# A change to a kernel

A Trainium2 kernel in raw Bass. Each change is traced through the code before it is run; then its result is given, and at the end why.

## The inputs

From the reference program:

~~~python
D_MODEL = 2048
BATCH = 1
SEQ = 256
DEPTH = 1
CHUNK = 64
HEAD_DIM = 128
N_MIX_HEADS = D_MODEL // HEAD_DIM
SB_HEADS = N_MIX_HEADS // 2
RET_HEADS = N_MIX_HEADS - SB_HEADS
SB_WIDTH = SB_HEADS * HEAD_DIM
RET_WIDTH = RET_HEADS * HEAD_DIM
MIX_WIDTH = SB_WIDTH + RET_WIDTH
IN_WIDTH = 3 * SB_WIDTH + 4 * RET_WIDTH
Q_BLOCK = 128
ROPE_THETA = 10000.0
PEER_HEADS = 8
PEER_KEYS = 128
PEER_EXPERTS = PEER_KEYS * PEER_KEYS
PEER_KEY_DIM = 256
PEER_HALF = PEER_KEY_DIM // 2
PEER_TOPK = 16
PEER_TOKEN_BLOCK = 128
LN_EPS = 1e-5
NORM_EPS = 1e-6
DEEPNORM_ALPHA = (2.0 * DEPTH) ** 0.25
DEEPNORM_BETA = (8.0 * DEPTH) ** -0.25
kernel_name = 'hybrid_sb_retention_peer_block'
_drawn_inputs = setup_inputs
def setup_inputs(seed: int = 0) -> dict:
    key = jax.random.key(seed)
    ks = jax.random.split(key, 14)
    f32 = jnp.float32
    def nrm(k, shape, scale):
        return scale * jax.random.normal(k, shape, f32)
    return {
        'x': jax.random.normal(ks[0], (BATCH, SEQ, D_MODEL), f32),
        'w_in': nrm(ks[1], (DEPTH, D_MODEL, IN_WIDTH), D_MODEL ** -0.5),
        'sb_norm_w': 1.0 + nrm(ks[2], (DEPTH, SB_WIDTH), 0.02),
        'ret_norm_w': 1.0 + nrm(ks[3], (DEPTH, RET_WIDTH), 0.02),
        'w_out': nrm(ks[4], (DEPTH, MIX_WIDTH, D_MODEL), DEEPNORM_BETA * MIX_WIDTH ** -0.5),
        'ln1_w': 1.0 + nrm(ks[5], (DEPTH, D_MODEL), 0.02),
        'ln1_b': nrm(ks[6], (DEPTH, D_MODEL), 0.02),
        'w_pq': nrm(ks[7], (DEPTH, D_MODEL, PEER_HEADS * PEER_KEY_DIM), D_MODEL ** -0.5),
        'sub_keys': nrm(ks[8], (DEPTH, PEER_HEADS, 2, PEER_KEYS, PEER_HALF), PEER_HALF ** -0.5),
        'expert_u': nrm(ks[9], (DEPTH, PEER_EXPERTS, D_MODEL), D_MODEL ** -0.5),
        'expert_v': nrm(ks[10], (DEPTH, PEER_EXPERTS, D_MODEL), DEEPNORM_BETA),
        'ln2_w': 1.0 + nrm(ks[11], (DEPTH, D_MODEL), 0.02),
        'ln2_b': nrm(ks[12], (DEPTH, D_MODEL), 0.02),
    }
def setup_inputs(seed=0):
    import zlib
    import numpy as np
    out = dict(_drawn_inputs(seed))
    spreads = {}
    factors = {'ret_norm_w': 3.145, 'ln2_w': 8.46, 'ln2_b': 8.457, 'sb_norm_w': 2.842}
    for name, (base, spread) in spreads.items():
        noise = np.random.default_rng([zlib.crc32(name.encode()), seed]).standard_normal(out[name].shape)
        drawn = base * np.exp(spread * noise) if base else spread * noise
        out[name] = __import__('jax').numpy.asarray(drawn.astype(out[name].dtype))
    for name, factor in factors.items():
        out[name] = (out[name] * factor).astype(out[name].dtype)
    return out
~~~

## The kernel

This version passes the check below. Parts that the changes do not touch are left out, as marked.

~~~python
from contextlib import ExitStack
import numpy as np
import concourse.bass as bass
from concourse import mybir
P = 128
SEQ, D = 256, 2048
TB = SEQ // P
KT = D // P
HD = 128
SBH, RTH = 8, 8
INW = 3 * SBH * HD + 4 * RTH * HD
CHUNK = 64
PH, PKEYS, TOPK = 8, 128, 16
SETS = 2 * PH
EXPERTS = PKEYS * PKEYS
NT = EXPERTS // P
COLS = 512
# ... lines 18 to 22 left out
G_IN, G_OUT, G_PQ = INW // COLS, D // COLS, D // COLS
# ... lines 24 to 26 left out
Q_V = Q_U + NT * 4
RAWS, SPLITS = 4, 4
PAIRS = NT // 2
PAIRS_A = 26
SOFT = TB * PH
PICKS = PAIRS_A
GATE0 = PICKS + 2
# ... lines 34 to 36 left out
AT_TURN, AT_Z, AT_SUMS, AT_VALUES = 2, 4, 9, 13
GATES = SEQ // 4
LATE = 2 * PAIRS_A - 1
AT_MIX0, AT_MIX1 = 24, 11
HALF = KT // 2
ROWS = 4
DMA1, DMA4 = 16, 16 * ROWS
# ... lines 44 to 50 stand in the diff
        base = 16512
        def at(name, shape, dt, offset):
            return nc.alloc_sbuf_tensor_at(name, [P, *shape], dt, offset=offset)
        A_HI, A_LO = base, base + 16384
# ... lines 55 to 60 stand in the diff
        split_hi = at("split_hi", [SPLITS, COLS], f32r, SPL)
        split_lo = at("split_lo", [SPLITS, COLS], f32r, SPL + 8192)
        small = at("small", [2, P], f32, KEEP)
        picks_t = at("picks_t", [3, SEQ], f32, KEEP + 1024)
        stats = at("stats", [256], f32, KEEP + 4096)
        moments = at("moments", [TB, RTH, 2], f32, W0 + 127616)
# ... lines 67 to 73 stand in the diff
        proj = at("proj", [TB, INW], f32, W0)
        x_nat = at("x_nat", [TB, D], f32, W0 + 57344)
        mixed = at("mixed", [TB, D], f32, W0 + 73728)
        x1_cols = at("x1_cols", [TB, D], f32, W0 + 73728)
        cst = at("cst", [4608], f32, W0 + 90112)
        norm_w = at("norm_w", [D], f32, W0 + 108544)
        qk_t = at("qk_t", [2, 2, SEQ], f32, W0 + 116736)
# ... lines 81 to 90 left out
        q_t = at("q_t", [KT, SEQ], f32, W0 + 32768)
# ... lines 92 to 98 left out
        pos_u = at("pos_u", [TB * PH, TOPK], u32, T0 + 5120)
        pos_f = at("pos_f", [2, TB * PH, TOPK], f32, T0 + 6144)
        pos_i = at("pos_i", [2, TB * PH, TOPK], u32, T0 + 8192)
# ... lines 102 to 107 left out
        head_i = at("head_i", [2, 2, TOPK], u32, W0 + 92160)
        head_b = at("head_b", [2, TOPK], f32, W0 + 92416)
        head_p = at("head_p", [2, TOPK], u32, W0 + 92544)
# ... lines 111 to 114 left out
        ps = ctx.enter_context(nc.psum_tensor("ps", [P, 8, COLS], f32))
        x1_dram = nc.dram_tensor("x1_dram", (P, TB, D), f32, kind="Internal").ap()
        ident, iota = small[:, 0, :], small[:, 1, :]
# ... lines 118 to 154 left out
        picks_turned, picks_ready = sem("picks_turned"), sem("picks_ready")
        dist_ready, hot_ready, weighted, gate_ready, gates_free = (
            sem(n) for n in ("dist_ready", "hot_ready", "weighted", "gate_ready", "gates_free"))
        ranked, set_staged, set_kept = sem("ranked"), sem("set_staged"), sem("set_kept")
        ones_ready, late_used = sem("ones_ready"), sem("late_used")
# ... lines 160 to 169 left out
        MEAN, VAR, RSTD, NHALF, SHIFT, BN = 0, 16, 48, 80, 112, 160
        class Chain:
            def __init__(self, eng, s):
                self.eng, self.sem, self.n = eng, s, 0
            def step(self, instruction):
                self.n += 1
                instruction.then_inc(self.sem, 1)
                self.eng.wait_ge(self.sem, self.n)
            def add(self, instruction):
                self.n += 1
                instruction.then_inc(self.sem, 1)
# ... lines 181 to 198 left out
        def _(sp):
            def dense(view, first_q, g, wait, col=None):
                for kk in range(KT // 2):
                    if wait or kk >= RAWS:
                        sp.wait_ge(lo_ready, g * KT + first_q + 2 * kk + 2 - 2 * RAWS)
                    sp.dma_start(raw[:, kk % RAWS, :, :],
                                 view[:, 2 * kk:2 * kk + 2, bass.ds(g * COLS if col is None else col, COLS)]
# ... lines 206 to 223 left out
            def u_half(i, k):
                j = i * 2 + k // 2
                for r in range(ROWS):
                    sp.dma_start(raw[32 * r:32 * r + 32, k, :, :].rearrange("p a (b d) -> p (a b) d", b=2),
                                 u_rows[k % 2, r, :, bass.ds(j * 4, 4), :]).then_inc(raw_ready[k], 16)
            def u_pair(i):
                for k in range(RAWS):
                    sp.wait_ge(dve_turned, turned_at(k, i - 1))
                    u_half(i, k)
            def v_half(j, hf, slot):
                sp.dma_start(raw[:, slot, :, :].rearrange("p a b -> p (a b)"),
                             v_v[bass.ds(j * P, P), hf * 1024:hf * 1024 + 1024]).then_inc(raw_ready[slot], 16)
# ... lines 236 to 295 left out
        def _(pe):
            pe.sem_inc(split_free, SPLITS)
            def turn(fill, sources):
                if fill >= 4:
                    pe.wait_ge(turn_done, fill - 3)
                for i, s in enumerate(sources):
                    last = nc.tensor.transpose(ps[:, 4 + fill % 4, i * P:(i + 1) * P], s, ident)
                last.then_inc(turned, 1)
# ... lines 304 to 307 left out
            def dense(g, parity, after=None):
                pe.wait_ge(acc_free, g + 1)
                for k in range(KT):
                    pe.wait_ge(lo_ready, g * KT + (k + 1))
                    for b in range(TB):
                        c = slice(b * P, (b + 1) * P)
                        last = three(ps[:, 2 * parity + b, :], act_hi[:, k, c], act_lo[:, k, c],
                                     split_hi[:, k % SPLITS, :], split_lo[:, k % SPLITS, :], k == 0, k == KT - 1)
                    last.then_inc(split_free, 1)
# ... lines 317 to 328 left out
            def sb_head(it):
                def after(k):
                    if k == AT_TURN:
                        pe.wait_ge(staged, it + 1)
                        pe.wait_ge(qk_out, it)
                        for n in range(4):
                            last = nc.tensor.transpose(ps[:, 4, n * P:(n + 1) * P], stage[:, n // 2, n % 2, :], ident)
                        last.then_inc(qk_turned, 1)
# ... lines 337 to 349 left out
                    if k == AT_VALUES:
                        pe.wait_ge(a_ready, it + 1)
                        pe.wait_ge(o_out, it)
                        v = bass.ds(it * HD + 2 * SBH * HD, HD)
# ... lines 354 to 363 left out
            def rt_cols(it, kind):
                first = (3 * SBH + kind * RTH + it) * HD
                return slice(first, first + HD)
            def turn_qk(it):
                pe.wait_ge(qk_out, SBH)
                pe.wait_ge(q_out, it)
                for n in range(4):
                    last = nc.tensor.transpose(ps[:, 4, n * P:(n + 1) * P], proj[:, n % 2, rt_cols(it, n // 2)], ident)
                last.then_inc(qk_turned, 1)
            def z_product(it):
# ... lines 374 to 378 left out
                nc.tensor.matmul(ps[:, 5, 256:384], qk_t[:, p, 1, P:SEQ], qk_t[:, p, 0, P:SEQ],
# ... lines 380 to 389 left out
            def turn_mixed(kind, f):
                b, col = f // 2, (kind * HALF + f % 2 * 4) * P
                pe.wait_ge(sb_ready, (b + 1) * SBH) if kind == 0 else pe.wait_ge(mixed_ready, b + 1)
                turn(F_MIX + 4 * kind + f, [mixed[:, b, col + i * P:col + (i + 1) * P] for i in range(4)])
            def rt_heads(first):
                def after(k):
                    n, it = first + k, (first + k) // 2
# ... lines 397 to 408 left out
            def out_half(pair, kind, after=None):
                for s in range(2):
                    if kind == 0:
                        pe.wait_ge(acc_free, G_IN + 2 * pair + s + 1)
                    for kk in range(HALF):
                        k, n = kind * HALF + kk, s * HALF + kk
                        pe.wait_ge(lo_ready, Q_OUT + (2 * pair + kind) * 2 * HALF + n + 1)
                        for b in range(TB):
                            c = slice(b * P, (b + 1) * P)
                            last = three(ps[:, 2 * s + b, :], act_hi[:, k, c], act_lo[:, k, c],
                                         split_hi[:, n % SPLITS, :], split_lo[:, n % SPLITS, :], k == 0, k == KT - 1)
                        last.then_inc(split_free, 1)
# ... lines 421 to 432 left out
            for f in range(4):
                for i in range(4):
                    last = nc.tensor.transpose(ps[:, 4 + f, i * P:(i + 1) * P], keys_nat[:, 4 * f + i, :], ident)
                last.then_inc(keys_turned, 1)
# ... lines 437 to 450 left out
            first = G_IN + G_OUT
            dense(first, 0, second_half)
            dense(first + 1, 1)
            with pe.Fori(1, G_PQ // 2) as i:
                for s in range(2):
                    dense(i * 2 + (first + s), s)
# ... lines 457 to 460 left out
            for f in range(8):
                if f >= 2:
                    pe.wait_ge(sc_out, f - 1)
                for i in range(4):
                    s, b = f % 4 * 4 + i, f // 4
                    last = nc.tensor.matmul(ps[:, 2 + f % 2, i * P:(i + 1) * P], q_t[:, s, b * P:(b + 1) * P],
                                            keys_t[:, s, :], start=True, stop=True)
                last.then_inc(sc_ready, 1)
            def score_pair(pair, after=None):
                for q in range(8):
                    if q % 4 == 0:
                        pe.wait_ge(score_free, pair * 2 + (q // 4 + 1))
                    pe.wait_ge(lo_ready, pair * 8 + (Q_U + q + 1))
                    for i in range(4):
                        last = three(ps[:, q // 4, 0:SEQ], split_hi[:, q % SPLITS, i * P:(i + 1) * P],
                                     split_lo[:, q % SPLITS, i * P:(i + 1) * P], act_hi[:, q % 4 * 4 + i, :],
                                     act_lo[:, q % 4 * 4 + i, :], q % 4 == 0 and i == 0, q % 4 == 3 and i == 3)
                    last.then_inc(split_free, 1)
                    if after:
                        after(q)
# ... lines 481 to 506 stand in the diff
                score_pair(i)
            score_pair(PAIRS - 1)
            def value_tile(n0, t, first, last_tile):
                pe.wait_ge(w_lo, (n0 // 4 + t + 1) if isinstance(n0, int) else n0 // 4 + (t + 1))
# ... lines 511 to 516 stand in the diff
                        last = three(ps[:, b * 4 + q % 4, :], whalf_hi[:, t, c], whalf_lo[:, t, c],
                                     split_hi[:, q % SPLITS, :], split_lo[:, q % SPLITS, :], first, last_tile)
                    last.then_inc(split_free, 1)
            def value_pair(n0, first):
                for t in range(2):
                    value_tile(n0, t, first and t == 0, False)
            pe.wait_ge(gates_free, GATES + 2)
            value_pair(0, True)
            with pe.Fori(1, NT // 2 - 1) as i:
                value_pair(i * 8, False)
            value_tile(NT * 4 - 8, 0, False, False)
            pe.wait_ge(w_lo, NT)
            pe.wait_ge(lo_ready, Q_V + NT * 4)
            for b in range(TB):
                c = slice(b * P, (b + 1) * P)
                for q in range(4):
                    last = three(ps[:, b * 4 + q, :], whalf_hi[:, 1, c], whalf_lo[:, 1, c], split_hi[:, q, :],
                                 split_lo[:, q, :], False, True)
                last.then_inc(values_ready, 1)
        @block.scalar
        def _(act):
            chain = Chain(act, a_chain)
# ... lines 539 to 549 left out
            def dense_group(g, parity, evacuate, after=None, by_rows=False):
# ... lines 551 to 555 left out
                if evacuate:
                    evacuate(g, parity)
# ... lines 558 to 563 left out
            def turned_hi(first, begin=0, end=8):
                for f in range(first + begin, first + end):
                    act.wait_ge(turned, f + 1)
                    fb, k = fill_place(f - first)
# ... lines 568 to 573 left out
            def to_proj(stride, first):
                def evacuate(g, parity):
                    act.wait_ge(split_free, g * KT + (KT + SPLITS))
                    nc.scalar.activation(proj[:, :, bass.ds(g * (stride * COLS) + first * COLS, COLS)],
                                         ps[:, 2 * parity:2 * parity + 2, :], ACT.Copy).then_inc(acc_free, 1)
# ... lines 579 to 582 left out
            def sb_head(it):
                def after(q):
# ... lines 585 to 593 left out
                    if q == AT_Z + 5:
                        act.wait_ge(soft_abs, it + 1)
                        nc.scalar.activation(soft_l[:, :], soft_l[:, :], ACT.Exp, scale=-1.0).then_inc(soft_exp, 1)
                    if q == AT_Z + 6:
                        act.wait_ge(soft_exp, it + 1)
                        nc.scalar.activation(soft_l[:, :], soft_l[:, :], ACT.Ln, bias=1.0).then_inc(soft_ready, 1)
# ... lines 600 to 603 left out
                    if q == AT_VALUES + 4:
                        act.wait_ge(o_ready, it + 1)
                        nc.scalar.activation(mixed[:, :, bass.ds(it * HD, HD)],
# ... lines 607 to 626 left out
            def rt_heads(first):
                def after(q):
                    n, it = first + q - 4, (first + q - 4) // 2
# ... lines 630 to 655 left out
            def scale_last(n, buf):
                act.wait_ge(shift_ready, n + 1)
                part = x_piece(buf, 3)
                nc.scalar.activation(part, part, ACT.Identity, scale=stats[:, RSTD + TB - 1:RSTD + TB],
                                     bias=stats[:, SHIFT:SHIFT + 1]).then_inc(last_scaled, 1)
# ... lines 661 to 665 left out
            def to_q(g, parity):
                n = g - G_IN - G_OUT
                act.wait_ge(split_free, g * KT + KT + SPLITS)
                nc.scalar.activation(q_nat[:, :, n * COLS:(n + 1) * COLS], ps[:, 2 * parity:2 * parity + 2, :],
# ... lines 670 to 675 left out
            to_q(g, g % 2)
            def split_u(pair, q, part_a):
                act.wait_ge(dve_turned, turned_at(q // 2, pair))
                act.wait_ge(split_free, pair * 8 + (Q_U + q + 1))
                src = u_cols[:, q // 2, q % 2, :] if part_a else ps[:, 4 + q % 4, :]
                nc.scalar.activation(split_hi[:, q % SPLITS, :], src, ACT.Copy).then_inc(hi_ready, 1)
# ... lines 682 to 689 stand in the diff
            def hot_rows(n, parity):
                act.wait_ge(dist_ready, n + 1)
# ... lines 692 to 698 stand in the diff
                    act.wait_ge(ranked, n - 1)
                nc.scalar.activation(head_s[:, s, :, :], sc3[:, bass.ds(n * 2, 2), :], ACT.Copy
                                     ).then_inc(set_staged, 1)
            def keep_set(n, s):
                act.wait_ge(ranked, n + 1)
                nc.scalar.activation(idx_f[:, bass.ds(n, 1), :, :].rearrange("p a c k -> p (a c) k"), head_i[:, s, :, :],
                                     ACT.Copy)
                nc.scalar.activation(best[:, bass.ds(n, 1), :].rearrange("p a k -> p (a k)"), head_b[:, s, :], ACT.Copy)
                nc.scalar.activation(pos_u[:, bass.ds(n, 1), :].rearrange("p a k -> p (a k)"), head_p[:, s, :],
                                     ACT.Copy).then_inc(set_kept, 1)
            def u_pair(pair, part_a, next_a, late_tiles=(), groups=None, kept=None, staged_set=None):
                for q in range(4, 8):
                    split_u(pair, q, part_a)
                gelu(pair, 0, 0 in late_tiles)
                if kept is not None:
                    keep_set(*kept)
                if staged_set is not None:
                    stage_set(*staged_set)
                split_u(pair + 1, 0, next_a)
                if groups is not None:
                    hot_rows(groups, 0)
                for q in range(1, 4):
                    split_u(pair + 1, q, next_a)
                gelu(pair, 1, 1 in late_tiles)
                if groups is not None:
                    hot_rows(groups + 1, 1)
            act.wait_ge(x1_out, 16)
            act.sem_inc(late_used, 2)
# ... lines 727 to 738 left out
            u_pair(0, True, True)
            with act.Fori(0, PH - 1) as i:
                u_pair(i * 2 + 1, True, True, kept=(i * 2, 0), staged_set=(i * 2 + 2, 0))
                u_pair(i * 2 + 2, True, True, kept=(i * 2 + 1, 1), staged_set=(i * 2 + 3, 1))
            u_pair(SOFT - 1, True, True, kept=(SOFT - 2, 0))
            u_pair(SOFT, True, True, kept=(SOFT - 1, 1))
            with act.Fori(SOFT + 1, PAIRS_A - 6) as i:
                u_pair(i, True, True)
# ... lines 747 to 749 left out
            with act.Fori(PAIRS_A - 6, PAIRS_A - 1) as i:
                u_pair(i, True, True)
            u_pair(PAIRS_A - 1, True, False, (1,))
            u_pair(PICKS, False, False, (0, 1))
            with act.Fori(GATE0 - 1, GATE0 - 1 + GATES // 2) as i:
                u_pair(i, False, False, (0, 1), i * 2 - (2 * GATE0 - 2))
            with act.Fori(GATE0 - 1 + GATES // 2, PAIRS - 1) as i:
                u_pair(i, False, False, (0, 1))
            for q in range(4, 8):
                split_u(PAIRS - 1, q, False)
            def split_w(n, t, static=False):
                act.wait_ge(split_free, n + (Q_V + SPLITS + 4 * t - 4) if static or t > 0 else n + (Q_V + SPLITS - 4))
                nc.scalar.activation(whalf_hi[:, t % 2, :],
                                     wexp[:, bass.ds(n // 4 + t, 1), :].rearrange("p a t -> p (a t)"), ACT.Copy
                                     ).then_inc(w_hi, 1)
            act.wait_ge(gates_free, GATES + 2)
# ... lines 766 to 771 left out
            act.wait_ge(late_used, NT - LATE + 2)
            with act.Fori(0, NT // 2 - 1) as i:
# ... lines 774 to 779 left out
            n = NT * 4 - 8
# ... lines 781 to 785 left out
        def _(dve):
            chain = Chain(dve, v_chain)
            vec = nc.vector
            def split(n, q):
                dve.wait_ge(hi_ready, n + (q + 1))
                vec.tensor_tensor(split_lo[:, q % SPLITS, :], raw[:, q // 2, q % 2, :],
                                  split_hi[:, q % SPLITS, :].bitcast(f32), ALU.subtract).then_inc(lo_ready, 1)
# ... lines 793 to 797 left out
            def turned_lo(first, order, begin=0, end=8):
                for f in range(first + begin, first + end):
                    dve.wait_ge(turn_hi, order * 8 + f - first + 1)
                    fb, k = fill_place(f - first)
                    vec.tensor_tensor(act_lo[:, k:k + 4, fb * P:(fb + 1) * P],
                                      ps[:, 4 + f % 4, :].rearrange("p (k t) -> p k t", k=4),
                                      act_hi[:, k:k + 4, fb * P:(fb + 1) * P].bitcast(f32), ALU.subtract
# ... lines 805 to 810 left out
            def sb_head(it):
                def after(q):
                    if q == AT_Z + 4:
                        dve.wait_ge(soft_abs, it + 1)
                        vec.tensor_tensor(z_sb[:, :], ps[:, 5, 0:384], masked, ALU.subtract).then_inc(z_masked, 1)
                    if q == AT_Z + 7:
# ... lines 817 to 819 left out
                        vec.scalar_tensor_tensor(out=soft_p[:, :], in0=z_sb[:, :], scalar=0.0, in1=soft_l[:, :],
                                                 op0=ALU.max, op1=ALU.add).then_inc(soft_max, 1)
                        dve.wait_ge(soft_max, it + 1)
                        vec.tensor_tensor(soft_p[:, :], soft_p[:, :], causal, ALU.mult).then_inc(spm_ready, 1)
                    if q == AT_SUMS + 4:
                        dve.wait_ge(c_ready, it + 1)
                        vec.tensor_tensor(soft_p[:, :], z_sb[:, :], ps[:, 6, 0:384], ALU.subtract).then_inc(la_ready, 1)
                    if q == AT_VALUES + 6:
                        dve.wait_ge(o_out, it + 1)
                        for b in range(TB):
                            vec.bn_stats(bn_sb[:, b, bass.ds(it * 6, 6)], mixed[:, b, bass.ds(it * HD, HD)]
# ... lines 831 to 840 left out
            def decayed(it):
# ... lines 842 to 844 left out
                vec.tensor_tensor(soft_a[:, p, :], ps[:, 5, 0:384], decay[:, it, :], ALU.mult).then_inc(a_ready, 1)
            def sb_variances():
# ... lines 847 to 850 left out
                dve.wait_ge(v_chain, chain.n)
# ... lines 852 to 856 left out
            def sb_norm(b, h):
                dve.wait_ge(rstd_ready, 1)
                r, cols = RSTD + SBH * b + h, slice(h * HD, h * HD + HD)
                vec.scalar_tensor_tensor(out=mixed[:, b, cols], in0=mixed[:, b, cols], scalar=stats[:, r:r + 1],
                                         in1=norm_w[:, cols], op0=ALU.mult, op1=ALU.mult).then_inc(sb_ready, 1)
# ... lines 862 to 869 left out
            def head_variances():
                dve.wait_ge(v_chain, chain.n)
                for it in range(RTH):
                    head_moments(it)
                dve.wait_ge(v_chain, chain.n)
                vec.tensor_scalar(stats[:, VAR:VAR + TB * RTH].rearrange("p (b h) -> p b h", b=TB),
                                  moments[:, :, :, 1], NORM_EPS, None, ALU.add).then_inc(var_ready, 1)
            NORM_STEPS = TB * 5
            def norm_step(step):
                b, part = (step // 4, step % 4) if step < TB * 4 else (step - TB * 4, 4)
# ... lines 880 to 887 left out
                else:
                    dve.wait_ge(v_chain, chain.n)
# ... lines 890 to 893 left out
            def mixed_lo(kind, f):
                dve.wait_ge(turn_hi, HALF + 4 * kind + f + 1)
                k = kind * HALF + f % 2 * 4
                part = act_hi[:, k:k + 4, f // 2 * P:(f // 2 + 1) * P]
                vec.tensor_tensor(act_lo[:, k:k + 4, f // 2 * P:(f // 2 + 1) * P],
                                  ps[:, 4 + f, :].rearrange("p (k t) -> p k t", k=4), part.bitcast(f32),
                                  ALU.subtract).then_inc(turn_done, 1)
# ... lines 901 to 930 left out
            def residual(g):
                dve.wait_ge(split_free, Q_OUT + g // 2 * 4 * HALF + (3 + g % 2) * HALF + SPLITS)
                s, part = g % 2, x_nat[:, :, g * COLS:(g + 1) * COLS]
                vec.scalar_tensor_tensor(out=part, in0=part, scalar=ALPHA, in1=ps[:, 2 * s:2 * s + 2, :],
                                         op0=ALU.mult, op1=ALU.add).then_inc(acc_free, 1)
# ... lines 936 to 945 left out
            def row_stats(n):
                for b in range(TB):
                    chain.add(vec.bn_aggr(stats[:, MEAN + 2 * b:MEAN + 2 * b + 2], stats[:, BN + 24 * b:BN + 24 * b + 24]))
                dve.wait_ge(v_chain, chain.n)
                vec.tensor_scalar(stats[:, VAR:VAR + TB], stats[:, MEAN + 1:MEAN + 2 * TB:2], LN_EPS, None, ALU.add
                                  ).then_inc(var_ready, 1)
                dve.wait_ge(rstd_ready, n + 3)
                last = MEAN + 2 * (TB - 1)
                vec.scalar_tensor_tensor(out=stats[:, SHIFT:SHIFT + 1], in0=stats[:, last:last + 1], scalar=-1.0,
                                         in1=stats[:, RSTD + TB - 1:RSTD + TB], op0=ALU.mult, op1=ALU.mult
                                         ).then_inc(shift_ready, 1)
            def norm_piece(buf, w, b_, n, turned_cols=False):
                blk, cols, part = n % 2, slice(n // 2 * 1024, n // 2 * 1024 + 1024), x_piece(buf, n)
                runs = "p (c q) -> p c q"
                chain.step(vec.scalar_tensor_tensor(out=part, in0=part, scalar=stats[:, MEAN + 2 * blk:MEAN + 2 * blk + 1],
                                                    in1=w[:, cols], op0=ALU.subtract, op1=ALU.mult))
                if turned_cols:
                    for r in range(ROWS):
                        some = slice(256 * r, 256 * r + 256)
                        last = vec.scalar_tensor_tensor(out=strided(x_piece(x1_cols, n))[:, r, :, :],
                                                        in0=part[:, some].rearrange(runs, c=8),
                                                        scalar=stats[:, RSTD + blk:RSTD + blk + 1],
                                                        in1=b_[:, cols][:, some].rearrange(runs, c=8),
                                                        op0=ALU.mult, op1=ALU.add)
                    return last
                return vec.scalar_tensor_tensor(out=part, in0=part, scalar=stats[:, RSTD + blk:RSTD + blk + 1],
                                                in1=b_[:, cols], op0=ALU.mult, op1=ALU.add)
# ... lines 973 to 992 left out
            def split_u(pair, q):
                dve.wait_ge(hi_ready, pair * 8 + (Q_U + q + 1))
                vec.tensor_tensor(split_lo[:, q % SPLITS, :], ps[:, 4 + q % 4, :],
                                  split_hi[:, q % SPLITS, :].bitcast(f32), ALU.subtract).then_inc(lo_ready, 1)
            def turn_u(pair, k, part_a=False):
                dve.wait_ge(raw_ready[k], pair * DMA4 + (U_RAW + DMA4))
                if part_a:
                    if not (isinstance(pair, int) and pair == 0):
                        dve.wait_ge(lo_ready, pair * 8 + (Q_U + 2 * k - 6))
                    dst = u_cols[:, k, :, :]
                else:
                    if not (isinstance(pair, int) and pair == PAIRS_A and k < 2):
                        dve.wait_ge(lo_ready, pair * 8 + (Q_U + 2 * k - 2))
                    dst = ps[:, 4 + k % 2 * 2:6 + k % 2 * 2, :]
                vec.transpose(dst.rearrange("p a (c g i) -> p g (a c) i", g=4, i=32),
# ... lines 1008 to 1014 left out
            class LoopChain:
                def __init__(self, i, first, steps):
                    self.i, self.first, self.steps, self.n = i, first, steps, 0
                def add(self, instruction):
                    self.n += 1
                    instruction.then_inc(v_chain, 1)
                    return self.n
                def until(self, n):
                    dve.wait_ge(v_chain, self.i * self.steps + (self.first + n))
# ... lines 1024 to 1030 left out
            c0 = chain.n
            def rank_set(lc, n, s):
# ... lines 1033 to 1040 left out
                top = [lc.add(vec.max(top_v[:, c, 0:8], cols[c])) for c in range(2)]
                left = []
                for c in range(2):
                    lc.until(top[c])
                    lc.add(vec.max_index(head_i[:, s, c, 0:8], top_v[:, c, 0:8], cols[c]))
                    left.append(lc.add(vec.match_replace(half_rest[c], top_v[:, c, 0:8], cols[c], LOWEST)))
                low = []
                for c in range(2):
                    lc.until(left[c])
                    low.append(lc.add(vec.max(top_v[:, c, 8:16], half_rest[c])))
                turn_u(n + 1, 1, True)
                lc.until(low[1])
                sums = lc.add(vec.tensor_tensor(cand[:, :, :], top_v[:, 0, :].unsqueeze(2).to_broadcast([P, TOPK, TOPK]),
                                                top_v[:, 1, :].unsqueeze(1).to_broadcast([P, TOPK, TOPK]), ALU.add))
                for c in range(2):
                    lc.add(vec.max_index(head_i[:, s, c, 8:16], top_v[:, c, 8:16], half_rest[c]))
                lc.until(sums)
                first = lc.add(vec.max(head_b[:, s, 0:8], pairs))
                turn_u(n + 1, 2, True)
                lc.until(first)
                lc.add(vec.max_index(head_p[:, s, 0:8], head_b[:, s, 0:8], pairs))
                rest_of = lc.add(vec.match_replace(rest[:, :], head_b[:, s, 0:8], pairs, LOWEST))
                lc.until(rest_of)
                second = lc.add(vec.max(head_b[:, s, 8:16], rest[:, :]))
                turn_u(n + 1, 3, True)
                lc.until(second)
                vec.max_index(head_p[:, s, 8:16], head_b[:, s, 8:16], rest[:, :]).then_inc(ranked, 1)
            with dve.Fori(0, PH) as i:
                lc = LoopChain(i, c0, TOP_STEPS)
                for s in range(2):
                    rank_set(lc, i * 2 + s, s)
                assert lc.n == TOP_STEPS, lc.n
            chain.n += PH * TOP_STEPS
# ... lines 1074 to 1085 stand in the diff
                    split_turn(pair, k)
                    if k == 2:
                        if groups is not None:
                            dve.wait_ge(gates_free, groups + 2)
                        late_tile(pair, -1)
                if groups is not None:
                    apply_gates(groups, 0)
                for k in (4, 5):
                    split_turn(pair, k)
                    if k == 4:
                        if groups is not None:
                            dve.wait_ge(gates_free, groups + 3)
                        late_tile(pair, 0)
                if groups is not None:
                    apply_gates(groups + 1, 1)
                if between:
                    between()
            def softmax_start():
                dve.wait_ge(set_kept, SOFT + 2)
                chain.step(vec.tensor_copy(gsum[:, 0, :], best[:, :, 0]))
                vec.tensor_tensor(best[:, :, :], best[:, :, :], gsum[:, 0, :].unsqueeze(2)
                                  .to_broadcast([P, TB * PH, TOPK]), ALU.subtract).then_inc(best_ready, 1)
                chain.step(vec.tensor_scalar(pos_i[:, 0, :, :], pos_u[:, :, :], 4, None, ALU.logical_shift_right))
                chain.step(vec.tensor_scalar(pos_i[:, 1, :, :], pos_u[:, :, :], TOPK - 1, None, ALU.bitwise_and))
                chain.step(vec.tensor_copy(flat(pos_f[:, :, :, :], "p a b c -> p (a b c)"),
# ... lines 1111 to 1115 left out
            c1 = chain.n
            with dve.Fori(0, TB * PH // 2) as i:
                lc = LoopChain(i, c1, DEC_STEPS)
                pair = i + (SOFT + 2)
                def compare(h):
                    row = pos_f[:, h, bass.ds(i * 2, 2), :].rearrange("p a k -> p (a k)")
                    return lc.add(vec.tensor_tensor(onehot[h][:, :, :], row.unsqueeze(2).to_broadcast([P, 2 * TOPK, TOPK]),
                                                    iota[:, 0:TOPK].unsqueeze(1).to_broadcast([P, 2 * TOPK, TOPK]),
                                                    ALU.is_equal))
                def select(h):
                    o4 = onehot[h][:, :, :].rearrange("p (a k) j -> p a k j", a=2)
                    return lc.add(vec.tensor_tensor(o4, o4, idx_f[:, bass.ds(i * 2, 2), h, :].unsqueeze(2)
                                                    .to_broadcast([P, 2, TOPK, TOPK]), ALU.mult))
                def collect(h):
                    dst = pick_n[:, h, :, :].rearrange("p b k -> p (b k)")
                    return lc.add(vec.tensor_reduce(dst[:, bass.ds(i * 2 * TOPK, 2 * TOPK)], onehot[h][:, :, :], AX.X,
                                                    ALU.add))
# ... lines 1133 to 1143 left out
            chain.n += TB * PH // 2 * DEC_STEPS
            def softmax_end():
                dve.wait_ge(exp_ready, 1)
                chain.step(vec.tensor_reduce(gsum[:, 0, :], best[:, :, :], AX.X, ALU.add))
                chain.step(vec.reciprocal(gsum[:, 1, :], gsum[:, 0, :]))
                vec.tensor_tensor(pick_n[:, 2, :, :].rearrange("p b (h k) -> p (b h) k", k=TOPK), best[:, :, :],
                                  gsum[:, 1, :].unsqueeze(2).to_broadcast([P, TB * PH, TOPK]), ALU.mult
# ... lines 1151 to 1153 left out
                turn_u(PAIRS_A, k)
            softmax_end()
            dve.wait_ge(lo_ready, Q_U + 8 * PAIRS_A)
            for k in range(2):
                split_u(PAIRS_A, 2 * k)
                split_u(PAIRS_A, 2 * k + 1)
# ... lines 1160 to 1173 stand in the diff
            with dve.Fori(GATE0 + GATES // 2, PAIRS - 1) as i:
                u_pair(i)
            split_turn(PAIRS - 1, 2, False)
            late_tile(PAIRS - 1, -1)
            split_turn(PAIRS - 1, 3, False)
            def split_w(n, t):
                dve.wait_ge(w_hi, (n // 4 + t + 1) if isinstance(n, int) else n // 4 + (t + 1))
                vec.tensor_tensor(whalf_lo[:, t % 2, :], wexp[:, bass.ds(n // 4 + t, 1), :].rearrange("p a t -> p (a t)"),
                                  whalf_hi[:, t % 2, :].bitcast(f32), ALU.subtract).then_inc(w_lo, 1)
# ... lines 1183 to 1188 left out
            with dve.Fori(0, NT // 2 - 1) as i:
# ... lines 1190 to 1195 left out
            n = NT * 4 - 8
# ... lines 1197 to 1201 left out
            for b in range(TB):
                dve.wait_ge(values_ready, b + 1)
                chain.step(vec.scalar_tensor_tensor(out=y_out[:, b, :], in0=x1_back[:, b, :], scalar=ALPHA,
                                                    in1=ps[:, 4 * b:4 * b + 4, :].rearrange("p n c -> p (n c)"),
                                                    op0=ALU.mult, op1=ALU.add))
                for c in range(4):
                    at_c = BN + 24 * b + 6 * c
                    chain.add(vec.bn_stats(stats[:, at_c:at_c + 6], y_out[:, b, c * COLS:(c + 1) * COLS]))
            dve.wait_ge(v_chain, chain.n)
# ... lines 1211 to 1214 left out
        def _(pool):
            chain = Chain(pool, g_chain)
            eng = nc.gpsimd
            eng.memset(stats[:, NHALF:NHALF + 32], -0.5).then_inc(halfexp, 1)
            eng.memset(scales[:, 0:1], SCALE).then_inc(scales_ready, 1)
            eng.memset(scales[:, 1:2], 1.0).then_inc(scales_ready, 1)
            def stage_head(it):
                pool.wait_ge(qk_turned, it)
                qk = proj[:, :, 0:2 * SBH * HD].rearrange("p b (a c) -> p a b c", a=2)
                eng.tensor_tensor(stage[:, :, :, :], qk[:, :, :, bass.ds(it * HD, HD)],
                                  scales[:, :].unsqueeze(2).unsqueeze(3).to_broadcast([P, 2, TB, HD]), ALU.mult
# ... lines 1226 to 1229 left out
            def rotary(kind, b, g):
# ... lines 1231 to 1234 left out
                chain.add(eng.tensor_tensor(rot[:, 1, :, 0:half], xs[:, :, half:HD],
                                            sin_t[:, b:b + 1, 0:half].to_broadcast([P, RTH, half]), ALU.mult))
                in_tile(g, 6)
                chain.add(eng.tensor_tensor(rot[:, 1, :, half:HD], xs[:, :, 0:half],
                                            sin_t[:, b:b + 1, half:HD].to_broadcast([P, RTH, half]), ALU.mult))
                in_tile(g, 9)
                chain.step(eng.tensor_tensor(rot[:, 0, :, :], xs,
                                             cos_t[:, b:b + 1, :].to_broadcast([P, RTH, HD]), ALU.mult))
                in_tile(g, 13)
                eng.tensor_tensor(xs, rot[:, 0, :, :], rot[:, 1, :, :], ALU.add).then_inc(rot_ready, 1)
# ... lines 1245 to 1260 left out
            def norm_last(n, buf, w, b_, done):
                pool.wait_ge(last_scaled, n + 1)
                part, cols = x_piece(buf, 3), slice(1024, D)
                chain.step(eng.tensor_tensor(part, part, w[:, cols], ALU.mult))
                if n == 0:
                    runs = "p (r c q) -> p r c q"
                    eng.tensor_tensor(strided(x_piece(x1_cols, 3)), part.rearrange(runs, r=ROWS, c=8),
                                      b_[:, cols].rearrange(runs, r=ROWS, c=8), ALU.add).then_inc(done, 1)
                else:
                    eng.tensor_tensor(part, part, b_[:, cols], ALU.add).then_inc(done, 1)
            pool.wait_ge(halfexp, 1)
            for n in range(4):
                pool.wait_ge(var_ready, n + 1)
                w = 16 if n < 2 else TB
                eng.tensor_tensor(stats[:, RSTD:RSTD + w], stats[:, VAR:VAR + w],
                                  stats[:, NHALF:NHALF + w], ALU.pow).then_inc(rstd_ready, 1)
                if n == 1:
                    pool.wait_ge(norms_in, 32)
                    for b in range(TB):
                        pool.wait_ge(gated, b + 1)
                        cols = slice(INW - RTH * HD, INW)
                        eng.tensor_tensor(proj[:, b, cols], proj[:, b, cols], norm_w[:, SBH * HD:D], ALU.mult
                                          ).then_inc(gate_weighted, 1)
                if n == 2:
                    norm_last(0, x_nat, ln_w, ln_b, x1_last)
                    def split_lo_u(pair, q):
                        pool.wait_ge(hi_ready, pair * 8 + (Q_U + q + 1))
                        eng.tensor_tensor(split_lo[:, q % SPLITS, :], u_cols[:, q // 2, q % 2, :],
                                          split_hi[:, q % SPLITS, :].bitcast(f32), ALU.subtract).then_inc(lo_ready, 1)
# ... lines 1290 to 1294 left out
                    eng.memset(wexp[:, LATE:free_rows, :], 1.0).then_inc(ones_ready, 1)
# ... lines 1296 to 1299 left out
                    eng.memset(wexp[:, free_rows:kept_rows, :], 1.0)
                    pool.wait_ge(topk_done, 1)
                    eng.memset(wexp[:, kept_rows:NT, :], 1.0).then_inc(ones_ready, 1)
                    pool.wait_ge(picks_ready, 1)
                    def distances(n, parity, wait):
                        if wait:
                            pool.wait_ge(gate_ready, n - 1)
                        eng.tensor_tensor(hot[:, parity, :, :, :],
                                          iota.unsqueeze(1).unsqueeze(1).to_broadcast([P, 2, 4, P]),
                                          picks_t[:, 0:2, bass.ds(n * 4, 4)].unsqueeze(3).to_broadcast([P, 2, 4, P]),
# ... lines 1310 to 1320 stand in the diff
                            distances(i * 2 + (s + 2), s, True)
                    weigh(GATES - 2, 0)
                    weigh(GATES - 1, 1)
            norm_last(1, y_out, ln2w, ln2b, y_last)
def constant_tables():
    inv = 10000.0 ** (-np.arange(0, HD, 2, dtype=np.float32) / HD)
    ang = np.arange(SEQ, dtype=np.float32)[:, None] * inv.astype(np.float32)[None, :]
    ang = np.concatenate([ang, ang], -1).astype(np.float32)
# ... lines 1329 to 1332 left out
    j, i = np.arange(P)[:, None], np.arange(SEQ)[None, :]
# ... lines 1334 to 1339 left out
    cst = np.concatenate([by_block(cos), by_block(sin), decay, (r >= c), np.ones((P, P)), causal,
                          np.where(causal, 0.0, BIG)], -1).astype(np.float32)
    small = np.stack([np.eye(P), np.broadcast_to(np.arange(P), (P, P))], 1).astype(np.float32)
    return np.ascontiguousarray(cst), np.ascontiguousarray(small)
_INS = ["x", "w_in", "sb_norm_w", "ret_norm_w", "w_out", "ln1_w", "ln1_b", "w_pq", "sub_keys",
        "expert_u", "expert_v", "ln2_w", "ln2_b"]
# ... lines 1346 to 1352 stand in the diff
    for name, a in named:
        arrays[f"in_{name}"] = a
        args.append(nc.dram_tensor(f"in_{name}", a.shape, mybir.dt.from_np(a.dtype), kind="ExternalInput").ap())
    args.append(nc.dram_tensor("out_y", (1, SEQ, D), mybir.dt.float32, kind="ExternalOutput").ap())
    layer_kernel(nc, *args)
    r = _run(nc, [arrays], core_ids=[0])
    return r.results[0]["out_y"]
~~~

## The check

Each version is built for the chip and then run in the instruction-level simulator with its race detector on. The run must end, and the outputs must be finite and agree with the reference within bounds. A version can fail by a data race, a semaphore race, a deadlock, NaN or inf, wrong values, a read of memory that it has not written, or a refusal by the build. The simulator fills memory that was never written with NaN and refuses most reads of bytes that still belong to an earlier tile.

## Change 1, to the kernel above

~~~diff
--- before.py
+++ after.py
@@ -44,7 +44,7 @@
 F_X, F_MIX, F_X1, F_Q = 0, 8, 16, 24
 def layer_kernel(nc, x, w_in, sb_norm_w, ret_norm_w, w_out, ln1_w, ln1_b, w_pq, sub_keys,
                  expert_u, expert_v, ln2_w, ln2_b, tables, small_tables, out):
-    f32, f32r, u32 = mybir.dt.float32, mybir.dt.float32r, mybir.dt.uint32
+    f32, f32r, u32, bf16 = mybir.dt.float32, mybir.dt.float32r, mybir.dt.uint32, mybir.dt.bfloat16
     ACT, ALU, AX = mybir.ActivationFunctionType, mybir.AluOpType, mybir.AxisListType
     ctx = ExitStack()
     with ctx:
@@ -55,6 +55,7 @@
         RAW, SPL = base + 32768, base + 49152
         KEEP = base + 65536
         W0 = 98272
+        SPARE = 1152
         act_hi = at("act_hi", [KT, SEQ], f32r, A_HI)
         act_lo = at("act_lo", [KT, SEQ], f32r, A_LO)
         raw = at("raw", [RAWS, 2, COLS], f32, RAW)
@@ -67,7 +68,9 @@
         soft_a = at("soft_a", [2, 384], f32, KEEP + 5120)
         pick_n = at("pick_n", [3, TB, P], f32, KEEP + 5120)
         hot = at("hot", [2, 2, 4, P], f32, KEEP + 5120)
-        late = at("late", [2, SEQ], f32, KEEP + 13312)
+        hot_b = at("hot_b", [2, 2, 4, P], bf16, SPARE)
+        rows_b = at("rows_b", [2, 4, 3, P], bf16, SPARE + 4096)
+        weights = at("weights", [SEQ, 3], bf16, SPARE + 10240)
         whalf_hi = at("whalf_hi", [2, SEQ], f32r, KEEP + 5120)
         whalf_lo = at("whalf_lo", [2, SEQ], f32r, KEEP + 7168)
         wexp = at("wexp", [NT, SEQ], f32, W0)
@@ -481,26 +484,33 @@
             def picks_after(q):
                 if q == 5:
                     pe.wait_ge(topk_done, 1)
-                    for a, bank, col in ((0, 2, 0), (1, 3, 0), (2, 2, SEQ)):
+                    for a in range(2):
                         for b in range(TB):
-                            last = nc.tensor.transpose(ps[:, bank, col + b * P:col + (b + 1) * P],
-                                                       pick_n[:, a, b, :], ident)
+                            last = nc.tensor.transpose(ps[:, 2, a * SEQ + b * P:a * SEQ + (b + 1) * P], pick_n[:, a, b, :],
+                                                       ident)
+                    last.then_inc(picks_turned, 1)
+            def weights_after(q):
+                if q == 3:
+                    pe.wait_ge(picks_ready, 1)
+                    for b in range(TB):
+                        last = nc.tensor.transpose(ps[:, 2, b * P:(b + 1) * P], pick_n[:, 2, b, :], ident)
                     last.then_inc(picks_turned, 1)
             def gates_after(n0):
                 def after(q):
                     if q % 4 == 1:
                         n, parity = n0 + q // 4, q // 4
                         pe.wait_ge(weighted, n + 1)
-                        pe.wait_ge(gates_free, n + 1)
+                        pe.wait_ge(gates_free, n + 2)
                         for i in range(4):
-                            last = nc.tensor.matmul(ps[:, 2 + parity, i * P:(i + 1) * P], hot[:, parity, 1, i, :],
-                                                    hot[:, parity, 0, i, :], start=True, stop=True)
+                            for part in range(3):
+                                last = nc.tensor.matmul(ps[:, 2, i * P:(i + 1) * P], hot_b[:, parity, 1, i, :],
+                                                        rows_b[:, parity, i, part, :], start=part == 0, stop=part == 2)
                         last.then_inc(gate_ready, 1)
                 return after
             with pe.Fori(0, PICKS) as i:
                 score_pair(i)
             score_pair(PICKS, picks_after)
-            score_pair(PICKS + 1)
+            score_pair(PICKS + 1, weights_after)
             with pe.Fori(GATE0, GATE0 + GATES // 2) as i:
                 score_pair(i, gates_after(i * 2 - 2 * GATE0))
             with pe.Fori(GATE0 + GATES // 2, PAIRS - 1) as i:
@@ -511,6 +521,8 @@
                 for q in range(4 * t, 4 * t + 4):
                     if first and q < 2:
                         pe.wait_ge(score_free, NT + q + 1)
+                    if first and q == 3:
+                        pe.wait_ge(late_used, NT - LATE + 2)
                     pe.wait_ge(lo_ready, n0 + (Q_V + q + 1))
                     for b in range(TB):
                         c = slice(b * P, (b + 1) * P)
@@ -682,8 +694,8 @@
             def gelu(pair, t, is_late):
                 act.wait_ge(split_free, pair * 8 + (Q_U + SPLITS + 4 * t + 4))
                 if is_late:
-                    act.wait_ge(late_used, pair * 2 + (t + 1 - LATE))
-                    dst = late[:, t, :]
+                    act.wait_ge(late_used, pair * 2 + (t + 2 - LATE))
+                    dst = ps[:, 3, t * SEQ:(t + 1) * SEQ]
                 else:
                     dst = wexp[:, bass.ds(pair * 2 + t, 1), :].rearrange("p a t -> p (a t)")
                 nc.scalar.activation(dst, ps[:, t, 0:SEQ], ACT.Gelu).then_inc(score_free, 1)
@@ -692,7 +704,8 @@
                 d = hot[:, parity, :, :, :].rearrange("p a t k -> p (a t k)")
                 nc.scalar.activation(d, d, ACT.Abs).then_inc(abs_ready, 1)
                 act.wait_ge(abs_ready, n + 1)
-                nc.scalar.activation(d, d, ACT.Relu, scale=-1.0, bias=1.0).then_inc(hot_ready, 1)
+                nc.scalar.activation(hot_b[:, parity, :, :, :].rearrange("p a t k -> p (a t k)"), d, ACT.Relu, scale=-1.0,
+                                     bias=1.0).then_inc(hot_ready, 1)
             sc3 = scores[:, :, :, :].rearrange("p b s k -> p (b s) k")
             def stage_set(n, s):
                 if not isinstance(n, int):
@@ -1074,12 +1087,12 @@
             def late_tile(pair, t):
                 dve.wait_ge(score_free, pair * 2 + (t + 3))
                 row = wexp[:, bass.ds(pair * 2 + t, 1), :].rearrange("p a t -> p (a t)")
-                vec.tensor_tensor(row, row, late[:, t % 2, :], ALU.mult).then_inc(late_used, 1)
+                vec.tensor_tensor(row, row, ps[:, 3, t % 2 * SEQ:(t % 2 + 1) * SEQ], ALU.mult).then_inc(late_used, 1)
             def apply_gates(n, parity):
                 dve.wait_ge(gate_ready, n + 1)
                 part = wexp[:, :, bass.ds(n * 4, 4)]
                 dve.wait_ge(late_used, n + (2 * GATE0 - LATE + 2))
-                vec.tensor_tensor(part, part, ps[:, 2 + parity, :].rearrange("p (t j) -> p j t", t=4), ALU.mult
+                vec.tensor_tensor(part, part, ps[:, 2, :].rearrange("p (t j) -> p j t", t=4), ALU.mult
                                   ).then_inc(gates_free, 1)
             def u_pair(pair, groups=None, between=None):
                 for k in (2, 3):
@@ -1160,14 +1173,21 @@
                 turn_u(PAIRS_A, k + 2)
             def picks_out():
                 dve.wait_ge(picks_turned, 1)
-                chain.step(vec.tensor_copy(picks_t[:, 0, :], ps[:, 2, 0:SEQ]))
-                chain.step(vec.tensor_copy(picks_t[:, 1, :], ps[:, 3, 0:SEQ]))
-                vec.tensor_copy(picks_t[:, 2, :], ps[:, 2, SEQ:2 * SEQ]).then_inc(picks_ready, 1)
+                chain.add(vec.tensor_copy(picks_t[:, 0, :], ps[:, 2, 0:SEQ]))
+                vec.tensor_copy(picks_t[:, 1, :], ps[:, 2, SEQ:2 * SEQ]).then_inc(picks_ready, 1)
+            def weights_out():
+                dve.wait_ge(picks_turned, 2)
+                left = picks_t[:, 2, :]
+                chain.step(vec.tensor_copy(weights[:, :, 0], ps[:, 2, 0:SEQ]))
+                chain.step(vec.tensor_tensor(left, ps[:, 2, 0:SEQ], weights[:, :, 0], ALU.subtract))
+                chain.step(vec.tensor_copy(weights[:, :, 1], left))
+                chain.step(vec.tensor_tensor(left, left, weights[:, :, 1], ALU.subtract))
+                vec.tensor_copy(weights[:, :, 2], left).then_inc(picks_ready, 1)
                 dve.sem_inc(gates_free, 2)
             dve.wait_ge(ones_ready, 1)
             u_pair(PICKS, between=picks_out)
             dve.wait_ge(ones_ready, 2)
-            u_pair(PICKS + 1)
+            u_pair(PICKS + 1, between=weights_out)
             with dve.Fori(GATE0, GATE0 + GATES // 2) as i:
                 u_pair(i, i * 2 - 2 * GATE0)
             dve.wait_ge(gates_free, GATES + 2)
@@ -1310,11 +1330,13 @@
                                           ALU.subtract).then_inc(dist_ready, 1)
                     def weigh(n, parity):
                         pool.wait_ge(hot_ready, n + 1)
-                        rows = hot[:, parity, 1, :, :]
-                        eng.tensor_tensor(rows, rows, picks_t[:, 2, bass.ds(n * 4, 4)].unsqueeze(2)
-                                          .to_broadcast([P, 4, P]), ALU.mult).then_inc(weighted, 1)
+                        eng.tensor_tensor(rows_b[:, parity, :, :, :],
+                                          hot_b[:, parity, 0, :, :].unsqueeze(2).to_broadcast([P, 4, 3, P]),
+                                          weights[:, bass.ds(n * 4, 4), :].unsqueeze(3).to_broadcast([P, 4, 3, P]), ALU.mult
+                                          ).then_inc(weighted, 1)
                     distances(0, 0, False)
                     distances(1, 1, False)
+                    pool.wait_ge(picks_ready, 2)
                     with pool.Fori(0, GATES // 2 - 1) as i:
                         for s in range(2):
                             weigh(i * 2 + s, s)
@@ -1346,7 +1368,7 @@
 def kernel(**inputs):
     import concourse.bacc as _bacc
     from concourse.bass_utils import run_bass_kernel_spmd as _run
-    nc = _bacc.Bacc("TRN2", target_bir_lowering=False, num_devices=1)
+    nc = _bacc.Bacc("TRN2", target_bir_lowering=False, num_devices=1, dynamic_dma_scratch_size=1024)
     cst, small = constant_tables()
     arrays, args = {}, []
     named = [(n, np.ascontiguousarray(inputs[n])) for n in _INS] + [("tables", cst), ("small_tables", small)]
~~~

### Trace

1. Hunks in diff order.
   - `bf16` is added to the dtype names, and `SPARE = 1152` is introduced.
   - `late` is removed. `hot_b`, `rows_b` and `weights` (bf16) are added from SPARE.
   - `picks_after` turns only picks 0 and 1, into bank 2. The new `weights_after` turns `pick_n[:, 2]` at q == 3 of pair PICKS + 1.
   - `gates_after` uses bank 2 alone, waits for `gates_free` n + 2, and runs three bf16 matmuls per token.
   - `value_tile` gains a `late_used` wait at q == 3.
   - `gelu` writes late tiles to bank 3 and waits one step later. `hot_rows` writes `hot_b`.
   - `late_tile` and `apply_gates` read banks 3 and 2.
   - `picks_out` shrinks. `weights_out` is new and holds the `gates_free` increment.
   - `weigh` writes `rows_b`, and Pool waits for `picks_ready` 2 after two `distances` calls.
   - The DMA scratch size becomes 1024.

2. Space.
   - `hot_b` is 2·2·4·128·2 = 4096 bytes, at 1152 to 5248.
   - `rows_b` is 2·4·3·128·2 = 6144 bytes, at 5248 to 11392.
   - `weights` is 256·3·2 = 1536 bytes, at 11392 to 12928.
   - All three end below `base = 16512` and are disjoint. The old base is 128 above 16384, and 1152 is 128 above 1024, which matches the smaller scratch. Whether any Pool-queue DMA needs more than 1024 is not visible in the printed lines.

3. Bank 3 for late tiles: can ScalarE write it while VectorE reads it? The Trainium skill's PSUM page makes two engines on one bank and quadrant a collision, even on different columns.
   - LATE = 51 and `late_used` starts at 2.
   - Tile 51 waits for 51 + 1 − 50 = 2, which holds at once. Tile 52 waits for 3, so the product of tile 51 is done. Tile 53 waits for 4.
   - In the other direction, `late_tile` waits for `score_free` pair·2 + t + 3, which is that tile's gelu.
   - Writes and reads of bank 3 therefore alternate strictly.

4. Does the stricter wait stop ScalarE for ever?
   - gelu(26, 0) needs tile 51, applied at `k == 2` of VectorE's pair 26. That needs splits 4 and 5, which ScalarE issues before the gelu.
   - gelu(26, 1) needs tile 52, applied at `k == 4`. That needs splits (27, 0) and (27, 1), also issued earlier.
   - The same order holds for middle pairs. The pair-63 lines are left out, so that end is not judged.

5. Single gate bank.
   - Gate n waits for `gates_free` n + 2. Gate 0 needs the 2 from `weights_out`, and gate 1 needs 3, which is `apply_gates(0)`. That call sits after `k == 3` and needs split (28, 7), whose slot is freed by TensorE's (28, 3), before q == 5.
   - Gate 63 needs 65, which is 63 groups applied.
   - The sequencer increment in `weights_out` follows stepped PSUM reads; the last copy reads only SBUF. No overlap on bank 2 appears.

6. Gate arithmetic.
   - The contraction is still over picks. The left operand is one-hot for pick 1, and the right operand is one-hot for pick 0 times a weight part.
   - The weight is split into three bf16 parts by copy and subtract, and a product with 0 or 1 is exact.
   - `start=part == 0` clears the bank's bits, but the earlier token's columns are finished and keep their data. The values agree with the old form.

7. Reuse of `hot_b` and `rows_b`. `distances(2)` waits for `gate_ready` 1, so gate 0 has read both. ScalarE's next `hot_b[0]` write follows `dist_ready` 3, and `weigh(2)` follows that Pool wait. Both buffers are ordered.

8. Who owns the bytes of `pick_n` now that its third plane is read later?
   - `pick_n = at("pick_n", [3, TB, P], f32, KEEP + 5120)` is 3·2·128·4 = 3072 bytes. Plane 2 lies at KEEP + 7168 to KEEP + 8192.
   - `hot = at("hot", [2, 2, 4, P], f32, KEEP + 5120)` starts at the same byte. Parity 0 spans KEEP + 5120 to KEEP + 9216, and its half a = 1 begins at KEEP + 7168. So `hot[:, 0, 1, 0:2, :]` is exactly plane 2 of `pick_n`.

9. Who writes `hot[0]`, and after what?
   - Pool runs `pool.wait_ge(picks_ready, 1)` and then `distances(0, 0, False)`, whose `gate_ready` wait is skipped. It writes all of `hot[:, 0]`.
   - Only afterwards comes `pool.wait_ge(picks_ready, 2)`, too late for this write.
   - In the old version `picks_ready` 1 implied that all three planes had been turned and copied out, so the overlay was safe.

10. When is plane 2 read? `weights_after` at q == 3 of pair 27 does `pe.wait_ge(picks_ready, 1)` and then transposes `pick_n[:, 2, b, :]`.
    - `picks_ready` 1 comes from `picks_out`, which waits for `picks_turned` 1. That covers only planes 0 and 1.
    - The same increment thus releases both the Pool write and the TensorE read of KEEP + 7168 to 8192. No printed semaphore runs from the transposes to Pool before `distances(0)`, and none from Pool to TensorE before the transposes.

11. Could another wait order them? ScalarE's `hot_rows(0, 0)` follows `dist_ready` 1 and also rewrites `hot[0]` by Abs, but it does not order the first Pool write. TensorE's first wait on `weighted` is at pair 28. The pair is therefore unordered. If Pool is earlier, the transposed weights are iota differences and the outputs would also be wrong.

12. Remaining items.
    - `picks_out` uses `chain.add` for the first copy. The second copy, on the same strict-FIFO engine, signals `picks_ready`, and that engine's writes to the two planes are disjoint.
    - `value_tile` waits for `late_used` 128 − 51 + 2 = 79, all 77 late tiles, before bank 3 is taken for values. The position of the last two late tiles on VectorE is left out.

13. Weighing. The banks, the counts and the arithmetic hold in the printed lines. The aliasing of `hot[0]` with plane 2 of `pick_n` is met at pair 27, independent of timing as an unordered write and read, and the race detector should report it before any output comparison. Wrong values would be its consequence. The forecast is a data race.

Verdict before the run: it fails with a data race (chance of passing: 4 in 100).

### Result

The version failed with a data race.

~~~text
RaceCondition: Single-core race (core 0)
WRITE(hot_60) without proper synchronization with prior op READ(pick_n_59) which is PE instruction #5101, but this WRITE is only synchronized with PE instructions through #5052.
Prior Instruction I-3575 :  PE Matmult wait:S[picks_ready]>=1 out=[dt.float32@ps_set+1024:[[4096, 128], [1, 128]]] in=[dt.float32@small_54_set:[[256, 128], [1, 128]], dt.float32@pick_n_59_set+512:[[768, 128], [1, 128]]] start_tensor_calc=True stop_tensor_calc=True is_transpose=True tile_size=(128, 128) tile_position=(0, 0) 
Current Instruction I-8022 :  PL TensorTensor wait:S[picks_ready]>=1 out=[dt.float32@hot_60_set:[[2048, 128], [1, 1024]]] in=[dt.float32@small_54_set+128:[[256, 128], [0, 2], [0, 4], [1, 128]], dt.float32@picks_t_55_set:[[768, 128], [256, 2], [1, 4], [0, 128]]] op=AluOpType.subtract  update:S[dist_ready]++1
~~~

## Trying a fix

Steps 8 to 10 found this: PE I-3575 reads `pick_n_59` from element 512, plane 2, and Pool I-8022 writes `hot_60`, both on `picks_ready` 1. The repair must separate the bytes: an earlier `picks_ready` 2 wait would hold `dist_ready`, hence ScalarE's splits of pair 28.

~~~diff
--- before.py
+++ after.py
@@ -67,5 +67,5 @@
         moments = at("moments", [TB, RTH, 2], f32, W0 + 127616)
         soft_a = at("soft_a", [2, 384], f32, KEEP + 5120)
-        pick_n = at("pick_n", [3, TB, P], f32, KEEP + 5120)
+        pick_n = at("pick_n", [3, TB, P], f32, SPARE + 11776)
         hot = at("hot", [2, 2, 4, P], f32, KEEP + 5120)
         hot_b = at("hot_b", [2, 2, 4, P], bf16, SPARE)
~~~

`pick_n` takes 3072 bytes, now 12928 to 16000: above `weights`, which ends at 12928, and below `base = 16512`. It no longer shares bytes with `hot`, so the first Pool write and the plane 2 transposes need no order, and no wait changes. The new risk in space is small. A fault hidden behind the first one may show: the left-out end of pair 63 with the stricter `late_used` waits, or the 1024-byte scratch. A pass is more likely than not. Chance of passing: 80 in 100.

The patched version passed the check.

The run confirms that separate bytes suffice; it was not run on a chip. The patch cures the fault, adds no order and gives up only 3072 spare bytes, leaving 512 below `base`. "The repair must separate the bytes" is too strong: a Pool wait for `picks_turned` 2 before `distances(0, 0, False)` would also put the write after the plane 2 transposes, and it was not run. "ScalarE's splits of pair 28" is too wide for the later `picks_ready` value: `split_u(pair + 1, 0, next_a)` precedes `hot_rows(groups, 0)`, so split 0 would not be held, and splits 1 to 7 would. Whether that closes a cycle rests on the left-out `split_turn`, and it was not run.

## Why change 1 failed

Buffers on the same bytes need an order from the last read of one to the first write of the other, and a shared increment that releases both sides gives none. The rule comes from the code and the run; the Trainium skill's architecture page says engines synchronize only through semaphores. Before the change, all three planes were turned before `picks_turned`, which protected the overlay. A chip would be harmed whenever Pool wins.

The trace in hindsight. The forecast was right. Steps 8 to 10 decided it, and they hold. Step 4's "The pair-63 lines are left out" is too broad: `late_tile(PAIRS - 1, -1)` and the splits 4 to 7 of that pair are printed, and its gelu calls are not. Recounted: plane 2 starts 5120 + 2048 = 7168 above `KEEP`, there are 77 late tiles, and the waits are 79 for the values and 65 for gate 63.

Step 12 closes the first `picks_out` copy, which has no wait directly after it, on queue order and the `picks_ready` increment of the second copy, for which Pool waits. The patched version keeps that line, which settles the simulator only. Steps 4 and 12 leave the pair-63 end to left-out lines, and step 2 leaves the 1024-byte scratch open. The patched version keeps both, and the simulator found no fault there. Step 11's wrong values were not seen in a run.

To carry over. When a change moves a read of one buffer later, list every buffer placed on the same bytes and check that the wait guarding the overlay's first write still covers the moved read.
